# A change to a kernel

A Trainium2 kernel in raw Bass. Each change is traced through the code before it is run; then its result is given, and at the end why.

## The inputs

From the reference program:

~~~python
D_MODEL = 1024
BATCH = 1
SEQ = 512
DEPTH = 2
D_FF = 4 * D_MODEL
NORM_EPS = 1e-6
N_EVEN = (DEPTH + 1) // 2
N_ODD = DEPTH // 2
GDN_HEADS = 8
GDN_HEAD_DIM = 64
GDN_WIDTH = GDN_HEADS * GDN_HEAD_DIM
GDN_CONV = 4
GDN_CHUNK = 64
SC_WIDTH = D_MODEL - GDN_WIDTH
SC_CONV = 3
EVEN_IN = 4 * GDN_WIDTH + 2 * GDN_HEADS + 3 * SC_WIDTH
NSA_HEADS = 16
NSA_HEAD_DIM = D_MODEL // NSA_HEADS
NSA_KV_GROUPS = 4
NSA_HPG = NSA_HEADS // NSA_KV_GROUPS
NSA_KV_WIDTH = NSA_KV_GROUPS * NSA_HEAD_DIM
CMP_BLOCK = 32
CMP_STRIDE = 16
CMP_HIDDEN = 256
SEL_BLOCK = 64
N_SELECT = 16
WINDOW = 512
Q_BLOCK = 128
ODD_IN = NSA_HEADS * NSA_HEAD_DIM + 6 * NSA_KV_WIDTH + 3 * NSA_HEADS
ROPE_THETA = 500000.0
ROPE_DIM = NSA_HEAD_DIM // 4
N_HEADS = D_MODEL // 128
QK_NOPE_DIM = 64
QK_ROPE_DIM = 32
QK_HEAD_DIM = QK_NOPE_DIM + QK_ROPE_DIM
V_HEAD_DIM = 64
ATTN_WIDTH = N_HEADS * V_HEAD_DIM
Q_LORA_RANK = D_MODEL // 4
KV_LORA_RANK = D_MODEL // 4
ROPE_THETA_2 = 10000.0
N_BRANCHES = 2
def setup_inputs(seed=0):
    out = dict(first_inputs(seed))
    for name, value in second_inputs(seed + 1).items():
        if name != "x":
            out[name + "_2"] = value
    return out
def setup_inputs(seed=0):
    import zlib
    import numpy as np
    out = dict(_drawn_inputs(seed))
    spreads = {}
    factors = {'mix_norm': 4.146,
     'mlp_norm': 5.125,
     'final_norm': 5.281,
     'ev_o_norm': 8.0,
     'od_cmp_pos': 3.553,
     'norm_g_2': 4.035,
     'q_latent_g_2': 8.0,
     'kv_latent_g_2': 8.0,
     'w_uq_2': 3.502,
     'q_head_g_2': 8.0,
     'k_head_g_2': 8.0,
     'b_merge_2': 7.545}
    for name, (base, spread) in spreads.items():
        noise = np.random.default_rng([zlib.crc32(name.encode()), seed]).standard_normal(out[name].shape)
        drawn = base * np.exp(spread * noise) if base else spread * noise
        out[name] = jnp.asarray(drawn.astype(out[name].dtype))
    for name, factor in factors.items():
        out[name] = (out[name] * factor).astype(out[name].dtype)
    return out
~~~

## The kernel

This version passes the check below. Parts that the changes do not touch are left out, as marked.

~~~python
import numpy as np
from concourse import mybir
F32 = mybir.dt.float32
F32R = mybir.dt.float32r
BF16 = mybir.dt.bfloat16
ACT = mybir.ActivationFunctionType
ALU = mybir.AluOpType
AX = mybir.AxisListType.X
P = 128
T = 512
D = 1024
KT = D // P
# ... lines 13 to 23 left out
MLA_H, MLA_QK, MLA_NOPE, MLA_ROPE = 8, 96, 64, 32
FG = 4
FK = T // 2 // P
ROPE_SWAP = np.roll(np.arange(MLA_ROPE), MLA_ROPE // 2)
# ... lines 28 to 58 left out
def rope_rows(theta, rot, base, width):
    f4 = np.float32
    half = rot // 2
    inv = (f4(theta) ** (-np.arange(half, dtype=f4) / f4(half))).astype(f4)
    ang = np.arange(T, dtype=f4)[None, :] * inv[:, None]
    cos, sin, part = np.ones((P, T), f4), np.zeros((P, T), f4), np.zeros((P, P), f4)
    for r0 in range(base, P, width):
        for i in range(half):
# ... lines 67 to 71 left out
            part[b, a], part[a, b] = -1.0, 1.0
    return cos, sin, part
def constant_arrays():
    f4 = np.float32
    eye, i, j = np.eye(P, dtype=f4), np.arange(P)[None, :], np.arange(P)[:, None]
    common = np.concatenate([eye, np.ones((P, P), f4)], 1)
    phase0 = np.concatenate([
        (i // 64 == j // 64).astype(f4), (j <= i).astype(f4), np.where(i >= j, f4(0), f4(NEG))], 1)
    cos, sin, rot = rope_rows(500000.0, NSA_ROT, 0, NSA_ROT)
    t = np.arange(T).reshape(NT, P).T[:, :, None]
    c = np.arange(N_CMP)[None, None, :]
    cmp_mask = np.where((c * 16 + 31 <= t) & (c < N_CMP - 1), f4(0), f4(NEG)).reshape(P, -1)
    phase1 = np.concatenate([np.where(i <= j, f4(0), f4(NEG)), cmp_mask, rot, cos, sin], 1)
# ... lines 85 to 88 left out
    phase2 = np.concatenate([np.cos(ang) * norm, -np.sin(ang) * norm, cos, sin, (i // 64 == j // 64).astype(f4),
# ... lines 90 to 92 left out
def stream_of(inp):
    blocks = []
    def pad(w, cols):
        return np.pad(w, ((0, 0), (0, cols - w.shape[1])))
    def add(tiles):
        tiles = list(tiles)
        assert len(tiles) % TILES == 0
        for n in range(0, len(tiles), TILES):
            blocks.append(np.concatenate(tiles[n:n + TILES], 1))
    def out_major(w):
        return [w[k:k + P, m:m + P] for m in range(0, w.shape[1], P) for k in range(0, w.shape[0], P)]
    def in_major(w):
        return [w[k:k + P, m:m + P] for k in range(0, w.shape[0], P) for m in range(0, w.shape[1], P)]
    def mlp(layer):
        up, down = inp["w_up"][layer], inp["w_down"][layer]
        for q in range(FF_PARTS):
            add(out_major(up[:, q * D:(q + 1) * D]))
            add(out_major(down[q * D:(q + 1) * D]))
    w = inp["ev_w_in"][0]
    ab = np.zeros((D, AB_ROWS), w.dtype)
    ab[:, 0:GDN_H], ab[:, 32:32 + GDN_H] = w[:, 2048:2056], w[:, 2056:2064]
    blocks.append(pad(np.concatenate([ab[k:k + P] for k in range(0, D, P)], 1), TILES * P))
    for first in (512, 0, 1024, 1536):
        add(out_major(w[:, first:first + 512]))
    for m in range(4):
        for first in (2064 + 512, 2064 + 1024, 2064):
            add(out_major(w[:, first + m * P:first + (m + 1) * P]))
    w = inp["ev_w_out"][0]
    add(out_major(w[512:]))
    add(out_major(w[:512]))
    mlp(0)
    w = inp["od_w_in"][0]
    order = [d for h in NSA_HEADS for d in range(h * NSA_D, (h + 1) * NSA_D)]
    q_order = [h * NSA_D + d for n, h in enumerate(NSA_HEADS) for d in NSA_ROWS[n % 2]]
    k_order = [g * NSA_D + d for g in range(NSA_G) for d in NSA_ROWS[g % 2]]
    gate = [3 * h + branch for branch in range(3) for h in NSA_HEADS]
    kc, vc, ks, vs, kw, vw = [w[:, 1024 + 256 * n:1280 + 256 * n] for n in range(6)]
    add(out_major(pad(w[:, 2560:2608][:, gate], P)))
    add(out_major(kc))
    add(out_major(vc))
    hidden = [out_major(inp[f"od_cmp_{name}_w1"][0]) for name in ("k", "v")]
    for key, half in NSA_FRONT:
        if key[0] == "cmp1":
            at = 16 * key[2] + 8 * half
            add(hidden[key[1]][at:at + 8])
        else:
            tile = {"q": w[:, q_order], "ks": ks[:, k_order]}[key[0]][:, key[1] * P:key[1] * P + P]
            add(out_major(tile))
    add(out_major(ks[:, k_order][:, P:]))
    add(out_major(kw[:, k_order]))
    add(in_major(np.concatenate([vs, vw], 1)))
    add(out_major(inp["od_w_out"][0][order]))
    mlp(1)
    ang = 2 * np.pi * (np.arange(T)[:, None] * np.arange(T)[None, :] % T) / T
    dft_even, dft_odd = np.cos(ang).astype(np.float32), np.sin(ang).astype(np.float32)
    dft_odd[0] = dft_even[T // 2]
    for l in range(LAYERS2):
        w = inp["w_in_2"][l]
        cq, ckv, kpe, za, uf, zf, ga, gf = np.split(w, np.cumsum([256, 256, 32, 512, 512, 512, 1024]), axis=1)
        kpe = np.concatenate([np.zeros((D, MLA_NOPE), w.dtype), kpe, kpe[:, ROPE_SWAP]], 1)
        for part in (ckv, cq, kpe, uf):
            add(out_major(part))
# ... lines 155 to 162 stand in the diff
        add(b for k in range(FK) for part in (dft_even, dft_odd) for b in in_major(part[k * P:(k + 1) * P]))
        pa, pf = out_major(inp["w_attn_proj_2"][l]), out_major(inp["w_fourier_proj_2"][l])
        for m in range(KT):
            add(out_major(ga[:, m * P:(m + 1) * P]))
            add(out_major(gf[:, m * P:(m + 1) * P]))
            add(pa[4 * m:4 * m + 4] + pf[4 * m:4 * m + 4])
        add(out_major(inp["w_out_2"][l]))
    return np.ascontiguousarray(np.stack(blocks))
def parameter_array(inp):
    out = np.zeros((P, PARAMS_N), np.float32)
    def put(name, a, n=0):
        at = PARAMS[name][0] + n
        out[:a.shape[0], at:at + a.shape[1]] = a
    def tiles(v):
        return v.reshape(-1, P).T
    out[:, PARAMS["eps"][0]] = EPS
    out[:, PARAMS["eps_qk"][0]] = MLA_QK * EPS
    for l in range(2):
        put("mix_norm", tiles(inp["mix_norm"][l]), l * KT)
        put("mlp_norm", tiles(inp["mlp_norm"][l]), l * KT)
    put("final_norm", tiles(inp["final_norm"]))
    put("conv", inp["ev_qkv_conv"][0].reshape(4, 12, P).transpose(2, 1, 0).reshape(P, 48))
    put("sc_conv", inp["ev_sc_conv"][0].reshape(3, 4, P).transpose(2, 1, 0).reshape(P, 12))
    put("o_norm", np.tile(inp["ev_o_norm"][0], 2)[:, None])
    put("a_log", inp["ev_a_log"][0][:, None])
    put("dt_bias", inp["ev_dt_bias"][0][:, None])
    out[0:GDN_H, PARAMS["ab_sign"][0]], out[32:32 + GDN_H, PARAMS["ab_sign"][0]] = 1, -1
    put("cmp_pos", inp["od_cmp_pos"][0].reshape(16, P).T)
    for k in range(2):
        put("cmp_k_w2", inp["od_cmp_k_w2"][0][k * P:(k + 1) * P][:, NSA_ROWS[0] + NSA_ROWS[1]], k * P)
        put("cmp_v_w2", inp["od_cmp_v_w2"][0][k * P:(k + 1) * P], k * NSA_D)
    for l in range(LAYERS2):
        put("norm2", tiles(inp["norm_g_2"][l]), l * KT)
        put("q_latent", tiles(inp["q_latent_g_2"][l]), l * 2)
        put("kv_latent", tiles(inp["kv_latent_g_2"][l]), l * 2)
        gain = inp["q_head_g_2"][l]
        put("q_nope", np.tile(gain[0:MLA_NOPE], 2)[:, None], l)
        put("q_pe", np.tile(gain[MLA_NOPE:], 4)[:, None], l)
        put("q_swap", np.tile(gain[MLA_NOPE + ROPE_SWAP], 4)[:, None], l)
        gain = inp["k_head_g_2"][l]
        put("k_head", np.concatenate([gain, gain[MLA_NOPE + ROPE_SWAP]])[:, None], l)
        put("k_nope", np.tile(inp["k_head_g_2"][l][0:MLA_NOPE], 2)[:, None], l)
# ... lines 205 to 234 left out
    if key[0] in ("kk1", "kk2", "qk"):
        return [(key[0], 2 * key[1] + s) for s in range(2)]
    if key[0] in ("y5", "d5"):
# ... lines 238 to 248 left out
def plan_core():
    block, bank, split, beside, early = {}, {}, {}, {}, set()
    uses, fills, turn, at = [0] * 8, [0] * 8, [0, 0], 0
    def use(key, pool):
        b = pool * GEMM_BANKS + turn[pool] % 4
        turn[pool] += 1
        take(key, b, key in early or pool == 1 and key[0] not in ("lat", "hs2", "kpe"))
    def take(key, b, announced=True):
# ... lines 257 to 262 left out
    def gemm(keys, blocks, pool=0, apart=False):
        nonlocal at
        if apart:
            early.update(keys[:-1])
        for key in keys:
            block[key] = (at, at + blocks - 1)
            use(key, pool)
        at += blocks
# ... lines 271 to 273 left out
        for key in keys:
# ... lines 275 to 279 left out
    def each(name, *rest, n):
        for m in range(n):
            gemm([(name, *rest, m)], 1)
# ... lines 283 to 289 left out
    gemm([("ab",)], 1)
    for t, tile in enumerate(GDN_TILES):
        gemm([tile], 1)
# ... lines 293 to 301 left out
    for m in range(0, KT, 2):
        gemm([("outb", m), ("outb", m + 1)], 1, apart=True)
# ... lines 304 to 313 left out
    for m in range(0, KT, 2):
        gemm([("out", 0, m), ("out", 0, m + 1)], 1, apart=True)
    mlp(0)
    norm(2)
    gemm([("gl_gates",)], 1)
    each("kc", n=2)
    each("vc", n=2)
    splits(*[("kc", kv, i) for kv in range(2) for i in range(2)])
    for key, half in NSA_FRONT:
        if half:
            block[key] = (block[key][0], at)
            at += 1
        else:
            gemm([key], 1)
    scratch("rcol")
    scratch("gateT")
    gemm([("ks", 1)], 1)
    scratch("kcb")
    scratch("vcb")
    each("kw", n=2)
    gemm([("v", tt) for tt in range(NT)], 4)
    for qt in range(NT):
        scratch("sc", qt)
        for i in ROPE_QUERIES.get(qt, ()):
            scratch("rope", i)
    for keys in BESIDE_V:
        for key in keys:
            scratch(*key)
    for j in range(8):
        take(("o1", j), 2 + j % 2, False)
    for n in range(len(NSA_ITEMS)):
        take_pair(("s1", n), (4, 0)[n % 2])
        take_pair(("t1", n), 6)
    each("out", 1, n=KT)
    mlp(1)
    norm("final")
    for l in range(LAYERS2):
        norm(4 + l)
        each("ckv", l, n=2)
        each("cq", l, n=2)
        gemm([("kpe", l, 0)], 1, pool=1)
        each("uf", l, n=4)
        for which in (1, 0):
# ... lines 357 to 364 stand in the diff
            scratch("hs2", l, "k", i)
        scratch("hs2", l, "q")
        each("za", l, n=4)
        each("zf", l, n=4)
        for j in range(4):
            take(("o2", l, j), j % 2, False)
            splits(("oa", l, j))
        for n in range(len(MLA_ITEMS)):
            take_pair(("s2", l, n), (2, 4)[n % 2])
            take_pair(("t2", l, n), 6)
        for k in range(FK):
            for g in range(FG):
                scratch("dd", l, g, k)
        gemm([("f", l, g) for g in range(FG)], FK, apart=True)
        splits(*[("of", l, g) for g in range(FG)])
        for m in range(KT):
            each("ga", l, m, n=1)
            each("gf", l, m, n=1)
            gemm([("ya2", l, m), ("yf2", l, m)], 1, apart=True)
            splits(("m", l, m))
        each("out2", l, n=KT)
    return block, bank, split, beside, early, at
class Core:
    pass
def place(nc, c):
    at = (nc.sbuf_base + 63) // 64 * 64
    top = nc.sbuf_usable_end
    def put(name, shape, offset, dtype=F32):
        size = (4 * int(np.prod(shape[1:])) + 31) // 32 * 32
        assert offset + size <= top, (name, offset + size - top)
        return nc.alloc_sbuf_tensor_at(name, shape, dtype, offset=offset), offset + size
    c.x, at = put("x", [P, KT, T], at)
    c.raw, at = put("raw", [P, RING, TILES * P], at)
    c.w_hi, at = put("w_hi", [P, RING, TILES * P], at, F32R)
    c.w_lo, at = put("w_lo", [P, RING, TILES * P], at, F32R)
    c.stage, at = put("stage", [P, 3, T], at)
    c.common, at = put("common", [P, COMMON_N], at)
    c.params, at = put("params", [P, PARAMS_N], at)
# ... lines 403 to 487 left out
    c.cn_hi, o = put("cn_hi", [P, 4, T], o, F32R)
    c.cn_lo, o = put("cn_lo", [P, 4, T], o, F32R)
# ... lines 490 to 493 left out
    c.q2_r, _ = put("q2_r", [P, MLA_H, T], o, F32R)
    c.q2, o = put("q2", [P, MLA_H, T], o)
# ... lines 496 to 502 left out
    c.q_root, _ = put("q_root", [P, NT, MLA_H], o + 2048)
# ... lines 504 to 606 left out
def program_tensor(pe, nc, c, block, bank, split, beside, early):
# ... lines 608 to 624 left out
    def read(key):
        b, n, _ = bank[key]
        pe.wait_ge(c.bank_read[b], n + 1)
# ... lines 628 to 631 left out
    def gemm(key, x_hi, x_lo, tile0=0, needs=None, cols=T, view=None, beside=None, width=P):
        out = claim(key)[0:width, 0:cols]
        if view:
            out = view(out)
        for k in range(len(x_hi)):
            b, t = block[key][0] + (tile0 + k) // TILES, (tile0 + k) % TILES
            if k == 0 or t == 0:
                pe.wait_ge(c.w_lo_ready, b + 1)
            if needs:
                needs(k)
            w = slice(t * width, t * width + width)
            ins = three(out, c.w_hi[:, b % RING, w], c.w_lo[:, b % RING, w], x_hi[k], x_lo[k],
                        k == 0, k == len(x_hi) - 1)
            if t == TILES - 1:
                ins.then_inc(c.block_used, 1)
            elif key in early and k == len(x_hi) - 1:
                ins.then_inc(fill(key), 1)
            if beside:
                beside(k)
    def token_major(keys, x_hi, x_lo, n_in, needs=None, beside=None):
        outs = [claim(key) for key in keys]
        first, last = block[keys[0]]
        for k in range(n_in):
# ... lines 655 to 657 left out
            if needs:
                needs(k)
# ... lines 660 to 668 left out
    def sum_squares(key, over, n=1, rows=P):
# ... lines 670 to 682 left out
    def parted(*key, first=0):
        return lambda k: pe.wait_ge(c.split_lo, split[(*key, first + k)] + 1)
    h_hi, h_lo = tiles(c.h_hi), tiles(c.h_lo)
    a_hi, a_lo = tiles(c.a_hi), tiles(c.a_lo)
    def mlp(layer):
        n = 2 * layer + 1
        for q in range(FF_PARTS):
            for m in range(KT):
                gemm(("up", layer, q, m), h_hi, h_lo, needs=parted("h", n) if q == m == 0 else None)
                if q == m == 0:
                    norm_sum(n)
            for m in range(KT):
                gemm(("down", layer, q, m), a_hi, a_lo, needs=parted("a", layer, q) if m == 0 else None)
    gemm(("ab",), h_hi, h_lo, needs=parted("h", 0), width=AB_ROWS)
# ... lines 697 to 815 left out
    for t, tile in enumerate(GDN_TILES):
        gemm(tile, h_hi, h_lo, beside=beside_tile(t))
# ... lines 818 to 821 left out
    def short_half(m):
        gemm(("outb", m), a_hi[4:8], a_lo[4:8], tile0=4 * (m % 2), needs=parted("yb") if m == 0 else None)
# ... lines 824 to 873 left out
    for m in range(KT):
        gemm(("out", 0, m), a_hi[0:4], a_lo[0:4], tile0=4 * (m % 2), needs=solved if m == 0 else None)
    mlp(0)
    gemm(("gl_gates",), h_hi, h_lo, needs=parted("h", 2))
    norm_sum(2)
    def block_hidden(key, half):
# ... lines 880 to 882 left out
        if not half:
            parted("kc", kv)(1)
# ... lines 885 to 892 left out
    for name in ("kc", "vc"):
        for i in range(2):
            gemm((name, i), h_hi, h_lo)
    for key, half in NSA_FRONT:
        if key[0] == "cmp1":
            block_hidden(key, half)
        else:
            gemm(key, h_hi, h_lo)
# ... lines 901 to 917 left out
    gemm(("ks", 1), h_hi, h_lo)
# ... lines 919 to 940 left out
    for qt in range(NT):
# ... lines 942 to 944 left out
        if qt < 2:
            gemm(("kw", qt), h_hi, h_lo)
# ... lines 947 to 988 left out
            n = i - 3
            j, qt, brs = NSA_ITEMS[n]
            if n % len(NSA_STEPS) == 0:
                outs[j] = claim(("o1", j))
                for s, o_rows in enumerate(halves_of):
                    r = slice(32 * ((2 * j + s) % 4), 32 * ((2 * j + s) % 4) + 32)
                    mm(outs[j][o_rows, :], c.vcb[r, 2 * (j // 4) + s, :], c.pcT[r, j // 2, :], start=True, stop=False)
            read(("t1", n))
            last = n % len(NSA_STEPS) == NSA_LAST
            for b, br in enumerate(brs):
                for kt in range(qt + 1):
                    for s, o_rows in enumerate(halves_of):
                        v0, at = br * 256 + (2 * (j // 4) + s) * 64, (b * (qt + 1) + kt) * P
                        ins = mm(outs[j][o_rows, qt * P:qt * P + P], c.v[:, kt, v0:v0 + 64], c.probT[:, n % 4, s, at:at + P],
                                 start=False, stop=last and kt == qt)
            if last:
                ins.then_inc(c.attn_out, 1)
    for m in range(KT):
        gemm(("out", 1, m), a_hi, a_lo, needs=(lambda k: read(("o1", k))) if m == 0 else None)
    mlp(1)
    k2 = {n: c.phase2[:, a:a + w] for n, (a, w) in PHASE2.items()}
    for l in range(LAYERS2):
        for name, n in (("ckv", 2), ("cq", 2), ("kpe", 1), ("uf", 4)):
            for i in range(n):
                gemm((name, l, i), h_hi, h_lo, needs=parted("h", 4 + l) if name == "ckv" and i == 0 else None)
                if name == "ckv" and i == 0:
                    norm_sum(5 if l else "final")
                if l == 0 and name == "cq" and i == 1:
                    norm_sum(4)
                if name == "uf" and i == 1:
                    for which in (1, 0):
                        sum_squares(("lat", l, which), ones, 2)
        rope_rows_in = slice(MLA_NOPE, MLA_QK)
        out = claim(("hs2", l, "rope"))
        pe.wait_ge(c.sq_ready, sums[0] + 1)
        mm(out[:, :], ones[rope_rows_in, :], c.sq[rope_rows_in, sums[0] % 2, :], start=True, stop=True).then_inc(c.sq_used, 1)
        sums[0] += 1
        cn_hi, cn_lo = tiles(c.cn_hi, 4), tiles(c.cn_lo, 4)
        for i in range(4):
# ... lines 1028 to 1034 stand in the diff
        q_sums = []
        def query_sums(first, last):
            if not q_sums:
                q_sums.append(claim(("hs2", l, "q"))[:, 0:NT * MLA_H].rearrange("p (n h) -> p n h", n=NT))
            for i in range(first, last):
                at = sums[0]
                pe.wait_ge(c.sq_ready, at + 1)
                over, h0, n = (k2["blk32_4"], 4 * i, 4) if i < 2 else (k2["blk64_2"][:, 0:P:64], 2 * (i - 2), 2)
                for qt in range(NT):
                    ins = mm(q_sums[0][:, qt, h0:h0 + n], c.sq[:, at % 2, qt * P:qt * P + P], over, start=i == qt == 0, stop=i == 5 and qt == NT - 1,
                             skip_group_check=True)
                ins.then_inc(c.sq_used, 1)
                sums[0] += 1
        b = block[("v2", l, 0)][0]
        pe.wait_ge(c.w_lo_ready, b + 1)
        for tt in range(NT):
            out, t = claim(("v2", l, tt)), slice(tt * P, tt * P + P)
            for k in range(2):
                w = slice(k * T, k * T + T)
                ins = three(out[:, :], c.cn_hi[:, 2 + k, t], c.cn_lo[:, 2 + k, t], c.w_hi[:, b % RING, w], c.w_lo[:, b % RING, w],
                            k == 0, k == 1)
            ins.then_inc(fill(("v2", l, tt)) if tt < NT - 1 else c.block_used, 1)
        query_sums(0, 2)
        def scores(quad):
            jj, qt = quad // NT, quad % NT
            if qt == 0:
                pe.wait_ge(c.heads_ready, 2 * l + jj + 1)
            t, keys = slice(qt * P, qt * P + P), [("s2", l, 2 * quad + i) for i in range(2)]
            outs = []
            for i in range(2):
                outs.append(claim_pair(keys[i]))
                j = 2 * jj + i
                q_hi, q_lo, k_hi, k_lo = c.q_hi[:, j, t], c.q2_r[:, 4 + j, t], c.k_hi[:, j, :], c.k2_r[:, j, :]
                for n, (q, k) in enumerate(((q_lo, k_hi), (q_hi, k_lo), (q_hi, k_hi))):
                    for s in range(2):
                        mm(outs[i][:, s, :], q[pair[s], :], k[pair[s], :], start=n == 0, stop=False)
            q_hi, q_lo, k_hi, k_lo = c.q2_r[:, 2 + jj, t], c.q2_r[:, jj, t], rope_keys_hi(c, l)[jj], c.k2_pe_r[:, jj, :]
            for n, (q, k) in enumerate(((q_lo, k_hi), (q_hi, k_lo), (q_hi, k_hi))):
                for i in range(2):
                    for s in range(2):
# ... lines 1075 to 1106 left out
        for z in range(8):
            gemm((("za", "zf")[z // 4], l, z % 4), h_hi, h_lo, beside=lambda k: first_items(z, k))
# ... lines 1109 to 1133 left out
        for k in range(FK):
            pe.wait_ge(c.w_lo_ready, first + k + 1)
            slot, last = (first + k) % RING, k == FK - 1
            for g in range(FG):
                read(("dd", l, g, k))
                for part in range(2):
                    w, d = slice(part * T, part * T + T), slice(part * P, part * P + P)
                    ins = three(outs[g][:, :], c.d_hi[:, k, g, d], c.d_lo[:, k, g, d], c.w_hi[:, slot, w], c.w_lo[:, slot, w],
                                k == part == 0, last and part == 1)
# ... lines 1143 to 1145 left out
        for m in range(KT):
            gemm(("ga", l, m, 0), h_hi, h_lo)
            gemm(("gf", l, m, 0), h_hi, h_lo)
            gemm(("ya2", l, m), a_hi[0:4], a_lo[0:4], needs=parted("oa", l) if m == 0 else None)
            gemm(("yf2", l, m), a_hi[4:8], a_lo[4:8], tile0=4, needs=parted("of", l) if m == 0 else None)
        m_hi, m_lo = tiles(c.m_hi), tiles(c.m_lo)
        for m in range(KT):
            gemm(("out2", l, m), m_hi, m_lo, needs=parted("m", l) if m == 0 else None)
# ... lines 1154 to 1160 left out
    key = {1: ("out", 0, k), 2: ("down", 0, FF_PARTS - 1, k), 3: ("out", 1, k), "final": ("down", 1, FF_PARTS - 1, k),
           5: ("out2", 0, k)}[n]
# ... lines 1163 to 1173 left out
def source_numbers(split):
    return {key: n for n, key in enumerate(k for k in split if k[0] in ("cn", "m"))}
def program_scalar(act, nc, c, block, bank, split, early, n_blocks):
# ... lines 1177 to 1182 left out
    def weights(upto):
        while count["w"] <= min(upto, n_blocks - 1):
# ... lines 1185 to 1189 left out
            f(c.w_hi[:, b % RING, 0:n], c.raw[:, b % RING, 0:n], ACT.Copy).then_inc(c.w_hi_ready, 1)
            count["w"] += 1
    def product(key):
        weights(block[key][1] + 2)
        if key in early:
            return filled(key)
        act.wait_ge(c.block_used, block[key][1] + 1)
        return c.psum[bank[key][0]]
# ... lines 1198 to 1201 left out
    def read(key):
        b, n, _ = bank[key]
        act.wait_ge(c.bank_read[b], n + 1)
    def release(key):
        return c.bank_read[bank[key][0]]
    def step(ins):
        ins.then_inc(c.scalar_step, 1)
        count["step"] += 1
        act.wait_ge(c.scalar_step, count["step"])
# ... lines 1211 to 1219 left out
    def log_mean(dst, key, width, n=1, rows=P):
# ... lines 1221 to 1225 left out
        for key, out in zip(keys, outs):
            log_mean(out, key, width, n)
        for key, out in zip(keys, outs):
# ... lines 1229 to 1231 left out
    def hi(key, dst, after=None):
        if after:
            read(after)
        elif key in source:
            act.wait_ge(c.split_src, source[key] + 1)
        f(dst, c.stage[:, split[key] % 3, :], ACT.Copy).then_inc(c.split_hi, 1)
# ... lines 1238 to 1246 left out
    def norm_hi(n, k):
        f(c.h_hi[:, k, :], c.x[:, k, :], ACT.Copy, scale=norm_gain(c, pa, n, k)).then_inc(c.split_hi, 1)
# ... lines 1249 to 1315 left out
    def beside_tile(t):
        for k in range(KT):
            for key in BESIDE.get((t, k), ()):
# ... lines 1319 to 1321 left out
                elif key[0] == "vt":
                    f(c.vtok[:, :, :].rearrange("p n d -> p (n d)"), filled(key)[:, :], ACT.Copy).then_inc(release(key), 1)
                elif key[0] == "y5":
                    for a in range(2):
                        odd, part = slice(64 * a + 32, 64 * a + 64), (*key, a)
                        f(c.Y5[odd, :], filled(part)[odd, 0:256], ACT.Copy, scale=-1.0).then_inc(release(part), 1)
                elif key[0] == "d5":
                    part = (*key, 1)
                    f(c.XT[64:96, :, :].rearrange("p s (n e) -> p (s n) e", n=NT)[:, :, 96:128],
                      filled(part)[64:96, 0:256].rearrange("p (n e) -> p n e", n=8), ACT.Copy).then_inc(release(part), 1)
                elif key[0] == "y6":
                    f(c.Y6[64:P, :], filled(key)[64:P, :], ACT.Copy, scale=-1.0).then_inc(release(key), 1)
                elif key[0] == "w":
                    f(c.wT[:, key[1], :], filled(key)[:, :], ACT.Copy).then_inc(release(key), 1)
# ... lines 1336 to 1418 left out
    def step_hi(ch):
        key, cols = ("ya", ch), slice(ch * P, ch * P + P)
        read(("o", ch))
        f(c.a_hi[:, 0:4, cols], c.stage[:, split[key] % 3, :].rearrange("p (a i) -> p a i", a=4), ACT.Copy).then_inc(c.split_hi, 1)
# ... lines 1423 to 1446 left out
    for kv in range(2):
        f(by_phase(c.kc_hi[:, kv, 4, :])[:, :, 0:2], block_positions(pa), ACT.Copy).then_inc(c.kc_hi_ready, 1)
        for i in range(2):
# ... lines 1450 to 1453 left out
            for g in range(2):
                for s in range(2):
                    ins = f(by_phase(c.kc_hi[64 * s:64 * s + 64, kv, 2 * i + g, :])[:, :, 0:N_CMP].rearrange("p h c -> p c h"),
                            tile[64 * g:64 * g + 64, s:T:2].rearrange("p (c h) -> p c h", h=8), ACT.Copy)
# ... lines 1458 to 1461 left out
        key, rows = rope_tiles[i]
# ... lines 1463 to 1469 left out
    for kv in range(2):
        for m in range(2):
            key, i = ("cmp1", kv, m), 2 * kv + m
            out = product(key)
# ... lines 1474 to 1482 left out
    key = ("kcb",)
    act.wait_ge(c.kcb_clear, 1)
    for s in range(2):
        rows = slice(64 * s, 64 * s + 64)
        src = filled(key)[rows, 0:P].rearrange("p (n s c) -> p n s c", s=2, c=N_CMP)[:, :, s]
        ins = f(c.kcb[rows, :, s, :], src, ACT.Copy)
    ins.then_inc(release(key), 1)
    passed("ks", 1)
    f(c.vcb[:, :, :].rearrange("p g d -> p (g d)"), filled(("vcb",))[:, 0:4 * NSA_D], ACT.Copy).then_inc(release(("vcb",)), 1)
# ... lines 1492 to 1494 left out
    def turned(qt):
        key = ("pcT", qt)
        f(c.pcT[:, :, qt * P:(qt + 1) * P], filled(key)[:, :].rearrange("p (i q) -> p i q", i=4), ACT.Copy)\
# ... lines 1498 to 1524 left out
    for tt in (2, 3):
        f(c.v[:, tt, :], c.psum[bank[("v", tt)][0]][:, :], ACT.Copy, scale=c.tiny[:, 20 + tt:21 + tt]).then_inc(release(("v", tt)), 1)
    for i in range(len(NSA_ITEMS) + 3):
        if 2 <= i < len(NSA_ITEMS) + 2:
# ... lines 1529 to 1531 left out
            f(c.probT[:, n % 4, :, 0:end], c.pairs[bank[key][0] // 2][:, :, 0:end], ACT.Copy).then_inc(release(key), 1)
# ... lines 1533 to 1538 left out
                    ins = f(c.prob[:, i % 4, s, e], c.pairs[bank[key][0] // 2][:, s, e], ACT.Exp, bias=c.nb[:, i % 4, m:m + 1],
                            accum_out=c.nb[:, i % 4, 4 + m:5 + m])
            ins.then_inc(release(key), 1)
        if i in (5, 11):
            weights(first + 4 + i // 6)
        if i >= 4 and (i - 4) % len(NSA_STEPS) == NSA_LAST:
            j = (i - 4) // len(NSA_STEPS)
            act.wait_ge(c.attn_out, j + 1)
            f(c.a_hi[:, j, :], c.psum[bank[("o1", j)][0]][:, :], ACT.Copy).then_inc(c.attn_hi, 1)
    act.wait_ge(c.attn_out, 8)
    f(c.a_hi[:, 7, :], c.psum[bank[("o1", 7)][0]][:, :], ACT.Copy).then_inc(c.attn_hi, 1)
    act.dma_start(c.phase2[:, :], c.in_phase2).then_inc(c.phase2_loaded, 16)
    products_before_norm(3, "out", 1)
    act.wait_ge(c.gain_ready, 1)
    mlp(1)
    for l in range(LAYERS2):
        first = block[("ckv", l, 0)][1]
        weights(first + 2)
        if l == 0:
            norm_root("final")
            weights(first + 3)
            for k in range(KT):
                norm_tile(4, k, split_too=False)
            weights(first + 4)
        norm_root(4 + l)
        for i in range(2):
            passed("cq", l, i)
        passed("kpe", l, 0)
        passed("uf", l, 1)
        for i in LATENTS:
            read((("cq", "ckv")[i // 2], l, i % 2))
            square(c.c[:, i, :])
        passed("uf", l, 2)
        rstds([("lat", l, 1), ("lat", l, 0)], 2 * P, 2)
        act.wait_ge(c.kpe_ready, l + 1)
        i, rope_part = count["sq"], slice(MLA_NOPE, MLA_QK)
        f(square_buffer(i, c.sq_used, i + 1)[rope_part, :], c.kpe[rope_part, :], ACT.Square).then_inc(c.sq_ready, 1)
        count["sq"] += 1
        passed("uf", l, 3)
# ... lines 1578 to 1586 stand in the diff
        for i in range(2):
            read(("uq", l, i))
            square(c.q2[:, i, :])
        count["used"] += 5
        for i in range(4):
            act.wait_ge(c.k_sum_ready, l * 4 + i + 1)
            key = ("hs2", l, "k", i)
            f(c.k_root[:, i, :], c.psum[bank[key][0]][:, :], ACT.Ln, bias=eps, scale=1.0 / MLA_QK).then_inc(release(key), 1)
        def value_out(tt):
            key = ("v2", l, tt)
            f(c.v2[:, tt, :], (filled if key in early else product)(key)[:, :], ACT.Copy).then_inc(release(key), 1)
        value_out(0)
        value_out(1)
        passed("v2", l, 0)
        for i in range(4):
            read(("hs2", l, "k", i))
            f(c.k_root[:, i, :], c.k_root[:, i, :], ACT.Exp, scale=-0.5).then_inc(c.k_root_ready, 1)
        value_out(2)
        value_out(3)
        def key_hi(i):
            act.wait_ge(c.heads_full, 6 * l + 3 + i)
            f(c.k_hi[:, i, :], c.k2[:, i, :], ACT.Copy).then_inc(c.heads_hi, 1)
            if i % 2:
                f(rope_keys_hi(c, l)[i // 2], c.k2_pe[:, i // 2, :], ACT.Copy).then_inc(c.heads_hi, 1)
        for i in range(2):
# ... lines 1612 to 1618 stand in the diff
            if i % 2:
                key_hi(i - 5)
                key_hi(i - 4)
        key, q_root = ("hs2", l, "q"), c.q_root[:, :, :].rearrange("p n h -> p (n h)")
        count["used"] += 6
        act.wait_ge(c.sq_used, count["used"])
        f(q_root, c.psum[bank[key][0]][:, 0:NT * MLA_H], ACT.Ln, bias=pa["eps_qk"]).then_inc(release(key), 1)
        read(key)
        f(q_root, q_root, ACT.Exp, scale=-0.5).then_inc(c.q_root_ready, 1)
        read(("za", l, 3))
        f(c.z_a[:, :, :], c.z_a[:, :, :], ACT.Silu).then_inc(c.z_ready, 1)
        for z in range(3):
            passed("zf", l, z)
        base = l * len(MLA_ITEMS)
        def probs(n):
            key = ("s2", l, n)
            j, qt = MLA_ITEMS[n]
            act.wait_ge(c.nb2_ready, base + n + 1)
            for s in range(2):
                ins = f(c.prob2[n % 3][:, s, :], c.pairs[bank[key][0] // 2][:, s, :], ACT.Exp, bias=c.nb2[:, n % 3, s:s + 1],
                        scale=c.q_root[:, qt, 2 * j + s:2 * j + s + 1], accum_out=c.nb2[:, n % 3, 2 + s:3 + s])
            ins.then_inc(release(key), 1)
        def turned_back(n):
            key = ("t2", l, n)
            out = c.pairs[bank[key][0] // 2]
            act.wait_ge(c.half_turned, base + n + 1)
            f(c.probT2[:, n % 2, 0, :], out[:, 0, :], ACT.Copy)
            filled(key)
            f(c.probT2[:, n % 2, 1, :], out[:, 1, :], ACT.Copy).then_inc(release(key), 1)
        def attn_hi(j):
            hi(("oa", l, j), c.a_hi[:, j, :], after=("o2", l, j))
        for q in range(MLA_QUADS + 1):
            if q:
                turned_back(2 * q - 2)
            if q < MLA_QUADS:
                probs(2 * q)
            if q == MLA_QUADS - 1:
                turned_back(2 * q - 1)
# ... lines 1657 to 1666 left out
        for k in range(FK):
            for g in range(FG):
                f(c.d_hi[:, k, g, :], filled(("dd", l, g, k))[:, 0:2 * P], ACT.Copy).then_inc(c.d_hi_ready, 1)
        read(("zf", l, 3))
        f(c.z_f[:, :, :], c.z_f[:, :, :], ACT.Silu).then_inc(c.z_ready, 1)
        for g in range(FG):
            product(("f", l, g))
# ... lines 1674 to 1689 left out
def program_vector(dve, nc, c, block, bank, split, early):
# ... lines 1691 to 1696 left out
    def product(key):
        if key in early:
            return filled(key)
        dve.wait_ge(c.block_used, block[key][1] + 1)
        return c.psum[bank[key][0]]
# ... lines 1702 to 1705 left out
    def read(key):
        b, n, _ = bank[key]
        dve.wait_ge(c.bank_read[b], n + 1)
    def release(key):
        return c.bank_read[bank[key][0]]
    def step(ins):
        ins.then_inc(c.vector_step, 1)
        count["step"] += 1
        dve.wait_ge(c.vector_step, count["step"])
# ... lines 1715 to 1718 left out
    def stage(key, writes=True):
# ... lines 1720 to 1753 left out
    def add_to_x(key, m):
        out = product(key)
        tt_op(c.x[:, m, :], c.x[:, m, :], out[:, :], ALU.add).then_inc(release(key), 1)
    def mlp(layer, next_norm):
        r = root(2 * layer + 1)
        for q in range(FF_PARTS):
            for m in range(KT + 1):
                if m < KT:
                    i, key = (layer * FF_PARTS + q) * KT + m, ("up", layer, q, m)
                    stt(c.relu[:, i % 2, :], product(key)[:, :], 0.0, r, ALU.max, ALU.mult).then_inc(release(key), 1)
# ... lines 1764 to 1780 left out
    key = ("ab",)
    tt_op(x_row, product(key)[ab, :], r[ab, :], ALU.mult).then_inc(release(key), 1)
# ... lines 1783 to 1786 left out
    def causal_taps(n):
        i = QKV_ORDER[n]
        key, u = ("qkv", i), c.sc[:, n % 2, :]
        y = product(key)
# ... lines 1791 to 1807 left out
    def beside_tile(t, steps):
        for k in steps:
            for key in BESIDE.get((t, k), ()):
# ... lines 1811 to 1822 left out
                elif key[0] == "kk1":
                    p = key[1]
                    parts = [("kk1", 2 * p + s) for s in range(2)]
                    for part in parts:
                        filled(part)
# ... lines 1828 to 1833 left out
                    for s, part in enumerate(parts):
                        n = slice(NT * s, NT * s + NT)
                        tt_op(c.Ld[rows, NT * part[1]:NT * part[1] + NT, :], out[rows, n, rows], decay_of_pair(p)[rows, n, rows], ALU.mult)\
                            .then_inc(release(part), 1)
                elif key[0] == "kk2":
# ... lines 1839 to 1842 left out
                    for s in range(2):
                        part = ("kk2", 2 * key[1] + s)
                        tt_op(c.MT[:, s, :], filled(part)[:, :], decay_of(part[1]), ALU.mult).then_inc(release(part), 1)
                elif key[0] == "qk":
                    for s in range(2):
                        part = ("qk", 2 * key[1] + s)
                        tt_op(decay_of(part[1]), filled(part)[:, :], decay_of(part[1]), ALU.mult).then_inc(release(part), 1)
# ... lines 1850 to 1861 left out
                elif key[0] == "d5":
                    part = (*key, 0)
                    out = filled(part)
                    v.tensor_copy(c.X[32:64, :, 0:32], tiles_of(out[32:64, 0:256], 8))
                    v.tensor_copy(c.XT[0:32, :, :].rearrange("p s (n e) -> p (s n) e", n=NT)[:, :, 32:64],
                                  tiles_of(out[0:32, 0:256], 8)).then_inc(release(part), 1)
# ... lines 1868 to 1878 left out
        key, y = ("l2", i), c.qkv[:, i, :]
# ... lines 1880 to 1889 left out
    def gated_conv(i):
        tile = ("hs", i)
        y, gated = product(tile), c.sc[:, 1, :]
# ... lines 1893 to 1900 left out
    for t, tile in enumerate(GDN_TILES):
# ... lines 1902 to 1911 left out
        elif tile[0] == "z":
            tt_op(c.z[:, tile[1], :], product(tile)[:, :], r, ALU.mult).then_inc(release(tile), 1)
        elif tile[0] == "cg":
            if tile[1]:
                lo(("yb", tile[1] - 1), c.a_hi[:, 3 + tile[1], :], c.a_lo[:, 3 + tile[1], :])
            tt_op(c.sc[:, 0, :], product(tile)[:, :], r, ALU.mult).then_inc(release(tile), 1)
        elif tile[0] == "bg":
            key, out = ("yb", tile[1]), product(tile)
# ... lines 1920 to 1943 left out
        o, key = c.psum[bank[("o", ch)][0]], ("ya", ch)
# ... lines 1945 to 1950 left out
        key, cols = ("ya", ch), slice(ch * P, ch * P + P)
# ... lines 1952 to 1992 left out
    key = ("gl_gates",)
    tt_op(c.gate_row[0:48, :], product(key)[0:48, :], r[0:48, :], ALU.mult).then_inc(release(key), 1)
    dve.wait_ge(c.kc_pad, 2)
    for n in range(5):
        if n < 4:
            kv, i = n // 2, n % 2
            bank_key = (("kc", "vc")[kv], i)
            tt_op(stage(("kc", kv, i)), product(bank_key)[:, :], r, ALU.mult).then_inc(release(bank_key), 1)
# ... lines 2001 to 2016 left out
    for key, half in NSA_FRONT:
        if key[0] == "q":
            stt(c.q[:, key[1], :], product(key)[:, :], NSA_D ** -0.5, r, ALU.mult, ALU.mult).then_inc(release(key), 1)
        if half:
            i, n = 2 * key[1] + key[2], 5 * N_CMP
            out, low = product(key), c.rope_t[:, i, 0:n]
# ... lines 2023 to 2028 left out
    def key_tile(name, i):
        dst = {"ks": c.ks, "kw": c.kw}[name]
        tt_op(dst[:, i, :], product((name, i))[:, :], r, ALU.mult).then_inc(release((name, i)), 1)
# ... lines 2032 to 2039 left out
        step(v.reduce_max(top, scores, axis=AX))
# ... lines 2041 to 2046 left out
        step(v.reduce_sum(total, e, axis=AX))
# ... lines 2048 to 2056 left out
        key, b, y = ("rope", i), 2 * (i % 2), c.rope_x[:, i, :]
# ... lines 2058 to 2078 left out
    for tt in range(2):
        v.tensor_scalar(c.v[:, tt, :], product(("v", tt))[:, :], c.tiny[:, 20 + tt:21 + tt], None, ALU.mult)\
# ... lines 2081 to 2118 left out
    for l in range(LAYERS2):
# ... lines 2120 to 2122 left out
        for i in LATENTS:
            key = (("cq", "ckv")[i // 2], l, i % 2)
            tt_op(c.c[:, i, :], product(key)[:, :], r, ALU.mult).then_inc(release(key), 1)
        if l == 0:
            dve.wait_ge(c.phase2_loaded, 16)
        pe_rows, swapped, key, k_gain = slice(MLA_NOPE, MLA_QK), slice(MLA_QK, P), ("kpe", l, 0), pa["k_head"][:, l:l + 1]
        sq0 = squares_before(l)
        tt_op(c.kpe[MLA_NOPE:P, :], product(key)[MLA_NOPE:P, :], r[MLA_NOPE:P, :], ALU.mult).then_inc(release(key), 1)
# ... lines 2131 to 2136 left out
        def group_out(g):
            key = ("uf", l, g)
            tt_op(c.u_f[:, g, :], product(key)[:, :], r, ALU.mult).then_inc(release(key), 1)
        def group_parts(g):
            u = c.u_f[:, g, :]
            read(("uf", l, g))
            v.memset(c.u_odd[g][:, 0:1], 0.0)
            tt_op(c.u_odd[g][:, 1:T // 2], u[:, 1:T // 2], u[:, T - 1:T // 2:-1], ALU.subtract)
            tt_op(u[:, 1:T // 2], u[:, 1:T // 2], u[:, T - 1:T // 2:-1], ALU.add).then_inc(c.u_even_ready, 1)
        group_out(0)
        group_out(1)
        for n in range(5):
            if n < 4:
                i = LATENTS[n]
                if n % 2 == 0:
                    root_c = rstd()
                w = pa[("q_latent", "kv_latent")[i // 2]][:, 2 * l + i % 2:2 * l + i % 2 + 1]
                stt(stage(("cn", l, i)), c.c[:, i, :], w, root_c, ALU.mult, ALU.mult).then_inc(c.split_src, 1)
            if n:
                i = LATENTS[n - 1]
                lo(("cn", l, i), c.cn_hi[:, i, :], c.cn_lo[:, i, :])
        group_out(2)
        group_out(3)
        for i in range(4):
            key = ("kn", l, i)
            v.tensor_copy(c.kn[i], product(key)[:, :]).then_inc(release(key), 1)
        dve.wait_ge(c.sq_used, sq0 + 5)
        rope_sum, key = c.norm[:, 1 - NORMS.index(4 + l) % 2, :], ("hs2", l, "rope")
        v.tensor_copy(rope_sum, c.psum[bank[key][0]][:, :]).then_inc(release(key), 1)
        read(key)
        step(tt_op(c.kpe[pe_rows, :], t0, t1, ALU.add))
        group_parts(0)
        group_parts(1)
        for i in range(4):
            dve.wait_ge(c.sq_used, sq0 + 6 + i)
            out = c.psum[bank[("hs2", l, "k", i)][0]]
            tt_op(out[:, :], out[:, :], rope_sum, ALU.add).then_inc(c.k_sum_ready, 1)
        group_parts(2)
        group_parts(3)
        def gate_tile(z):
            key, dst = ((("za", "zf")[z // 4]), l, z % 4), (c.z_a, c.z_f)[z // 4]
# ... lines 2178 to 2185 stand in the diff
        for i in range(4):
            dve.wait_ge(c.k_root_ready, l * 4 + i + 1)
            for s in range(2):
                r0 = 32 * (2 * (i % 2) + s)
                ins = tt_op(c.k2_pe[r0:r0 + 32, i // 2, :], c.kpe[pe_rows, :], c.k_root[64 * s:64 * s + MLA_ROPE, i, :], ALU.mult)
            stt(c.k2[:, i, :], c.kn[i], nope_gain, c.k_root[:, i, :], ALU.mult, ALU.mult).then_inc(c.heads_full, 1)
            if i == 1:
                gate_tile(0)
        rope_hi = rope_keys_hi(c, l)
        halves = [[(c.q2_r[:, i, :], c.q2[:, i, :], c.q2_r[:, 2 + i, :]) for i in range(2)]]
        for jj in range(2):
            both = (2 * jj, 2 * jj + 1)
            halves.append([(c.q2_r[:, 4 + i, :], c.q2[:, 4 + i, :], c.q_hi[:, i, :]) for i in both])
            halves.append([(c.k2_r[:, i, :], c.k2[:, i, :], c.k_hi[:, i, :]) for i in both]
                          + [(c.k2_pe_r[:, jj, :], c.k2_pe[:, jj, :], rope_hi[jj])])
        n = 12 * l
        for z, tiles_lo in enumerate(halves):
            gate_tile(1 + z)
            for low, full, high in tiles_lo:
                n += 1
                dve.wait_ge(c.heads_hi, n)
                ins = tt_op(low, full, high.bitcast(F32), ALU.subtract)
            if z in (2, 4):
                ins.then_inc(c.heads_ready, 1)
        base = l * len(MLA_ITEMS)
        dve.wait_ge(c.z_ready, 2 * l + 1)
        dve.wait_ge(c.q_root_ready, l + 1)
        def gated_out(j):
            dve.wait_ge(c.attn_out, 8 + 4 * l + j + 1)
            tt_op(stage(("oa", l, j)), c.psum[bank[("o2", l, j)][0]][:, :], c.z_a[:, j, :], ALU.mult)\
                .then_inc(release(("o2", l, j)), 1)
        def low_out(j):
            lo(("oa", l, j), c.a_hi[:, j, :], c.a_lo[:, j, :])
        for q in range(MLA_QUADS + 2):
            if q < MLA_QUADS:
                for n in (2 * q, 2 * q + 1):
                    key, (j, qt), nb = ("s2", l, n), MLA_ITEMS[n], c.nb2[:, n % 3, 0:2]
                    filled(key)
                    step(v.reduce_max(nb, c.pairs[bank[key][0] // 2][:, :, :], axis=AX, negate=True))
# ... lines 2225 to 2248 left out
        for g in range(FG + 1):
            if g < FG:
                key = ("f", l, g)
                tt_op(stage(("of", l, g)), product(key)[:, :], c.z_f[:, g, :], ALU.mult).then_inc(release(key), 1)
            if g:
                lo(("of", l, g - 1), c.a_hi[:, 3 + g, :], c.a_lo[:, 3 + g, :])
        for m in range(KT + 1):
            if m < KT:
                g = [c.sig[:, 2 * (m % 2) + branch, :] for branch in range(2)]
                for branch, name in enumerate(("ga", "gf")):
                    key = (name, l, m, 0)
                    tt_op(g[branch], product(key)[:, :], r, ALU.mult).then_inc(release(key), 1)
                for branch, key in enumerate((("ya2", l, m), ("yf2", l, m))):
                    out = product(key)
# ... lines 2263 to 2278 left out
def build(nc, in_x, in_weights, in_common, in_phase0, in_phase1, in_phase2, in_params, out):
# ... lines 2280 to 2283 left out
    with ctx:
# ... lines 2285 to 2295 left out
        def _(sp):
# ... lines 2297 to 2306 left out
            with sp.Fori(1, n_blocks // RING) as turn:
                for slot in range(RING):
                    sp.wait_ge(c.w_lo_ready, (turn - 1) * RING + slot + 1)
                    sp.dma_start(c.raw[:, slot, :], in_weights[turn * RING + slot]).then_inc(c.raw_loaded[slot], 16)
# ... lines 2311 to 2319 left out
        def _(pool):
# ... lines 2321 to 2326 left out
            with pool.Fori(1, n_blocks // RING) as turn:
                for slot in range(RING):
                    pool.wait_ge(c.w_hi_ready, turn * RING + slot + 1)
# ... lines 2330 to 2357 left out
~~~

## The check

Each version is built for the chip and then run in the instruction-level simulator with its race detector on. The run must end, and the outputs must be finite and agree with the reference within bounds. A version can fail by a data race, a semaphore race, a deadlock, NaN or inf, wrong values, a read of memory that it has not written, or a refusal by the build. The simulator fills memory that was never written with NaN and refuses most reads of bytes that still belong to an earlier tile.

## Change 1, to the kernel above

~~~diff
--- before.py
+++ after.py
@@ -155,8 +155,8 @@
         ukv = inp["w_ukv_2"][l].reshape(256, MLA_H, 2, 64)
         add(out_major(ukv[:, :, 0].reshape(256, 512)))
         uq = inp["w_uq_2"][l].reshape(256, MLA_H, MLA_QK)
-        uq_parts = [uq[:, :, MLA_NOPE:], uq[:, :, MLA_NOPE + ROPE_SWAP], uq[:, :, 0:MLA_NOPE]]
-        add(out_major(np.concatenate([part.reshape(256, -1) for part in uq_parts], 1)))
+        uq = np.concatenate([uq[:, :, MLA_NOPE:].reshape(256, -1), uq[:, :, 0:MLA_NOPE].reshape(256, -1)], 1)
+        add(out_major(pad(uq, 8 * P)))
         add(in_major(ukv[:, :, 1].reshape(256, 512)))
         add(out_major(za))
         add(out_major(zf))
@@ -357,8 +357,8 @@
             scratch("lat", l, which)
         splits(*[("cn", l, i) for i in LATENTS])
         gemm([("kn", l, i) for i in range(4)], 1, apart=True)
-        for i in range(2):
-            gemm([("uq", l, 4 * i + n) for n in range(4)], 1, apart=True)
+        gemm([("uq", l, n) for n in range(4)], 1, apart=True)
+        gemm([("uq", l, n) for n in range(4, 6)], 1, apart=True)
         gemm([("v2", l, tt) for tt in range(NT)], 1, apart=True)
         scratch("hs2", l, "rope")
         for i in range(4):
@@ -1028,7 +1028,7 @@
             gemm(("kn", l, i), cn_hi[2:4], cn_lo[2:4], tile0=2 * i, needs=parted("cn", l, first=2) if i == 0 else None)
         if l == 0:
             pe.wait_ge(c.phase2_loaded, 16)
-        for h in range(MLA_H):
+        for h in range(6):
             gemm(("uq", l, h), cn_hi[0:2], cn_lo[0:2], tile0=2 * (h % 4), needs=parted("cn", l) if h == 0 else None)
             if 2 <= h < 6:
                 sum_squares(("hs2", l, "k", h - 2), k2["blk64_2"])
@@ -1578,9 +1578,9 @@
         for i in LATENTS:
             hi(("cn", l, i), c.cn_hi[:, i, :])
         passed("kn", l, 3)
-        for i in range(MLA_H):
+        for i in range(6):
             key = ("uq", l, i)
-            f(c.q2[:, i, :], product(key)[:, :], ACT.Copy).then_inc(release(key), 1)
+            f(c.q2[:, i if i < 2 else i + 2, :], product(key)[:, :], ACT.Copy).then_inc(release(key), 1)
             if 1 <= i < 5:
                 read(("kn", l, i - 1))
                 square(c.kn[i - 1])
@@ -1612,7 +1612,7 @@
             act.wait_ge(c.heads_full, 6 * l + 1 + i)
             f(c.q2_r[:, 2 + i, :], c.q2[:, i, :], ACT.Copy).then_inc(c.heads_hi, 1)
         for i in range(4, MLA_H):
-            read(("uq", l, i))
+            read(("uq", l, i - 2))
             square(c.q2[:, i, :])
             f(c.q_hi[:, i - 4, :], c.q2[:, i, :], ACT.Copy).then_inc(c.heads_hi, 1)
             passed("za", l, i - 4)
@@ -2178,8 +2178,9 @@
             tt_op(dst[:, z % 4, :], product(key)[:, :], r, ALU.mult).then_inc(release(key), 1)
         for i in range(2):
             dve.wait_ge(c.sq_ready, sq0 + 9 + i + 1)
-            read(("uq", l, 2 + i))
+            read(("uq", l, i))
             y, t = c.q2[:, i, :], c.q2[:, 2 + i, :]
+            step(v.stream_shuffle(t, y, ROPE_SWAP.tolist()))
             stt(t, t, pa["q_swap"][:, l:l + 1], k2["sin4"], ALU.mult, ALU.mult)
             step(stt(y, y, pa["q_pe"][:, l:l + 1], k2["cos4"], ALU.mult, ALU.mult))
             tt_op(y, y, t, ALU.add).then_inc(c.heads_full, 1)
~~~

### Trace

1. The diff, hunk by hunk.
 - `stream_of`: the uq weights lose the swapped columns. They become 256 rope plus 512 nope columns, padded to `8 * P`.
 - `plan_core`: the two groups of four uq keys become one group of four and one of two, each on 1 block with `apart=True`. This touches pool-0 banks, `early` and `turn`.
 - Tensor program: `range(MLA_H)` becomes `range(6)`, with the same `tile0=2 * (h % 4)`.
 - Scalar program, evacuation: six products go to q2 slots 0, 1, 4, 5, 6, 7.
 - Scalar program, second loop: `read(("uq", l, i))` becomes `read(("uq", l, i - 2))`.
 - Vector program: the read becomes `("uq", l, i)`, and a `stream_shuffle` from `y` into `t` is added under `step`.

2. Does the weight stream keep its block count? `out_major` of a [256, 1024] array gives 8 column groups with 2 row tiles each, 16 tiles in all. The kn group puts 4 keys of 2 tiles in one block, and a ckv key puts KT = 8 tiles in one, so TILES is 8. The 16 tiles fill two blocks. The plan takes one block for each `gemm` call, hence two, so the later block numbers still match. Block one holds keys 0 to 3, and block two holds key 4 in tiles 0 and 1, key 5 in tiles 2 and 3, and zeros in tiles 4 to 7.

3. Do the column tiles carry the right data? Tiles 0 and 1 are 8 heads times 32 rope rows. Tiles 2 to 5 are 8 heads times 64 nope rows. Keys 2 to 5 go to `i + 2`, which is slots 4 to 7. These are the slots that `square(c.q2[:, i, :])` and `c.q_hi[:, i - 4, :]` read for i = 4 to 7, and their new reads name keys 2 to 5. Names and slots agree.

4. Who announces each product? `apart` runs `early.update(keys[:-1])`. In the first group keys 0, 1, 2 are early and key 3 is not. In the second group key 4 is early and key 5 is not. The PE increments are `if t == TILES - 1: ins.then_inc(c.block_used, 1)` and `elif key in early and k == len(x_hi) - 1: ins.then_inc(fill(key), 1)`. By hand:
 - h = 0: `tile0` 0, t = 0, 1; early, so fill is incremented.
 - h = 3: `tile0` 6, t = 6, 7; t = 7 increments `block_used`.
 - h = 4: `tile0` 0, t = 0, 1; early, so fill is incremented.
 - h = 5: `tile0` = 2 * (5 % 4) = 2, t = 2, 3; t never reaches 7 and the key is not early.
 So key 5 increments nothing. Before the change h = 7 reached t = 7 in this block.

5. Does anything wait for that increment? In the Scalar program `product(("uq", l, 5))` finds the key outside `early` and runs `act.wait_ge(c.block_used, block[key][1] + 1)`. With the second uq block numbered B, this needs `block_used` >= B + 1. When the PE has passed h = 5 the count is B: blocks 0 to B - 1 are counted, B is not.

6. Could a later block meet this wait? The next printed `block_used` increment is on the last v2 tile: `ins.then_inc(fill(("v2", l, tt)) if tt < NT - 1 else c.block_used, 1)`, for tt = 3. Whether the PE can reach it depends on banks. Pool 0 follows `turn[pool] % 4`. With kn at turns a to a+3, uq 0 to 3 reuse the same four banks, uq 4 takes bank a and uq 5 takes bank a+1. Then v2 0 takes a+2, v2 1 takes a+3, v2 2 takes a and v2 3 takes a+1. The body of `scratch` is left out, so whether it advances pool 0 is not printed. The hs2 scratches come after the v2 keys in the plan, so they cannot move these turns.

7. So v2 3 claims the bank that uq 5 holds. The body of `claim` is left out, but a claim of a reused bank has to wait for its release, and `bank_read[bank]` is what evacuations increment. The release of uq 5 is `.then_inc(release(key), 1)` on the Scalar copy, which is itself behind the wait of step 5. The cycle is: Scalar waits for v2 3's increment, v2 3 waits for the release of uq 5, and that release is Scalar's next instruction. There is a second loop too: `value_out` for v2 0 and v2 1 also lies behind that copy on the in-order Scalar queue.

8. Does the conclusion survive if the claim were to let the PE through? Each layer would still come up one increment short. The last out2 product of layer 1 needs `block_used` >= the total block count, while at most the total minus 2 increments are ever made. Its consumer would then wait for ever. Either way the run cannot end, so the finding does not rest on the unseen claim.

9. Remaining places: the PE sums. `if 2 <= h < 6` still runs four `sum_squares` for h = 2 to 5, and Scalar still squares `kn[i - 1]` for i = 1 to 4. The counts match, so `sq0 + 9` and `count["used"] += 5` hold.

10. Does the shuffle read written bytes? Slot i is written by the Scalar copy of uq i, and `read(("uq", l, i))` waits for that copy's release. `square(c.q2[:, i, :])` reads the slot before it is overwritten, which `c.sq_ready` at `sq0 + 9 + i + 1` guards. The shuffle writes slot 2 + i in full before `stt(t, t, ...)` reads it, and `step` waits on `vector_step` in between. A same-engine read after write needs such a wait, since the Trainium skill's VectorE page says the DRAIN does not make it safe.

11. Is the operand legal? Source and destination are fp32 SBUF on all 128 partitions with one start quadrant. The list is 32 long and rolls each 32-row head by 16, so every quadrant is permuted alike; that is the swap the former weight columns gave. The GPSIMD page of the Trainium skill names `STREAM_SHUFFLE` as a permuting crossbar on this engine.

12. Slot 2 + i also aliases `q2_r`, since both are put at the same `o`. The Scalar copy into `c.q2_r[:, 2 + i, :]` waits for `heads_full`, incremented by the Vector add after `t` has been read, so that overlap is ordered.

13. Weighing: the layout, the slots and the shuffle hold up. The partly used second uq block leaves `block_used` one short on every schedule, and the first wait on it, Scalar's for uq 5 in layer 0, sits in a cycle with v2 3's bank. No race, NaN or value comparison comes before it in the printed code. The forecast is a deadlock.

Verdict before the run: it deadlocks (chance of passing: 3 in 100).

### Result

The version deadlocked.

~~~text
DeadlockException: Deadlock detected!
simulate(): machine quiescent with 19 timeline(s) still parked — deadlock:
  Core 0: ACT waits for PE, PE waits for ACT.
  The program has branches, so an instruction said to be still to come may never run.
  Core 0: ACT is stuck at I-2158 (Activation, kernel.py:1583): block_used (Sem132) is 213 and must be >= 214. PE I-13642 (Matmult, kernel.py:631) would add 1, but comes 5 instructions after I-13637, where PE is stuck; 96 more instructions would add to it.
  Core 0: PE is stuck at I-13637 (Matm
~~~

## Trying a fix

Steps 4, 5 and 7 found this: at kernel.py:1583 ACT needs `block_used` 214, has 213, and PE is parked before the increment at I-13642. The message is cut within PE's entry. Key 5 must end on tile 7; moving its tiles leaves other `gemm` calls alone.

~~~diff
--- before.py
+++ after.py
@@ -157,5 +157,5 @@
         uq = inp["w_uq_2"][l].reshape(256, MLA_H, MLA_QK)
         uq = np.concatenate([uq[:, :, MLA_NOPE:].reshape(256, -1), uq[:, :, 0:MLA_NOPE].reshape(256, -1)], 1)
-        add(out_major(pad(uq, 8 * P)))
+        add(out_major(np.concatenate([uq[:, 0:4 * P], np.zeros((256, 2 * P), uq.dtype), uq[:, 4 * P:]], 1)))
         add(in_major(ukv[:, :, 1].reshape(256, 512)))
         add(out_major(za))
@@ -360,4 +360,5 @@
         gemm([("uq", l, n) for n in range(4)], 1, apart=True)
         gemm([("uq", l, n) for n in range(4, 6)], 1, apart=True)
+        turn[0] += 2
         gemm([("v2", l, tt) for tt in range(NT)], 1, apart=True)
         scratch("hs2", l, "rope")
@@ -1030,5 +1031,5 @@
             pe.wait_ge(c.phase2_loaded, 16)
         for h in range(6):
-            gemm(("uq", l, h), cn_hi[0:2], cn_lo[0:2], tile0=2 * (h % 4), needs=parted("cn", l) if h == 0 else None)
+            gemm(("uq", l, h), cn_hi[0:2], cn_lo[0:2], tile0=2 * (h % 4) + 4 * (h // 4), needs=parted("cn", l) if h == 0 else None)
             if 2 <= h < 6:
                 sum_squares(("hs2", l, "k", h - 2), k2["blk64_2"])
~~~

Keys 4 and 5 take tiles 4 to 7, matching the zeros now in tiles 0 to 3, so h = 5 increments `block_used`. Two missing keys also shifted pool 0; z tiles 6 and 7, evacuated after `gate_tile(5)`, would likely hold banks 2 and 3 that the first `s2` pair claims. `turn[0] += 2` restores every later bank. Six `uq` releases still match their reads. The left-out score schedule and the shuffle's first run remain the risks. Chance of passing: 85 in 100.

The patched version passed the check.

The run confirms that tiles 4 to 7 supply the missing increment, and the patch cures the fault while keeping the six products and the shuffle (the stream still has two uq blocks, padded with zeros); the patched version was not run on a chip. "must end on tile 7" is too strong: an explicit `block_used` increment would also do. `turn[0] += 2` rests on a guess at left-out lines and was never tested alone. It gives up nothing of the change.

## Why change 1 failed

The rule is the code's: a product outside `early` is announced only by its block's `block_used` increment, which `gemm` issues on tile `TILES - 1`, so, with `gemm` left as it is and no other increment added, some product has to end on that tile. Before the change h = 3 and h = 7 did so for the two uq blocks. A chip would hang too, since the hang page of the Trainium skill names unsatisfiable waits as a cause.

The trace in hindsight. The forecast was right, and steps 4 to 7 decided it.

One claim is false. Step 7 says "There is a second loop too: `value_out` for v2 0 and v2 1". Those tiles hold banks a+2 and a+3, while v2 2 and v2 3 need a and a+1. No PE claim before the increment waits for their release, so that is delay, not a loop.

Step 7's claim rested on a left-out body; the message settles that PE waits for ACT before the increment. Step 6's doubt about `scratch` did not matter. Step 8's alternative remains not run. The shuffle of steps 10 to 12 also stands in the patched version, which passed.

To carry over. When a change removes output tiles from a weight block whose completion is counted on its last tile, check that some remaining instruction still makes that increment, and who waits on the count.
